# Reordering the distance-mask build after the LRU projection, and splitting the final RMS norm between VectorE and ScalarE

A Trainium2 kernel in raw Bass, reviewed for correctness before it was run.

## The reference

~~~python
import math
import jax, jax.numpy as jnp
from jax import lax
import numpy as np
D_MODEL = 2048
BATCH = 1
SEQ = 256
DEPTH = 1
ATTN_HEADS = 16
HEAD_DIM = 128
ATTN_W = ATTN_HEADS * HEAD_DIM
DILATED_GROUPS = ((128, 1), (512, 4), (2048, 16))
BLK = 128
LRU_W = D_MODEL
LRU_HEADS = 16
LRU_BLK = LRU_W // LRU_HEADS
CONV_W = 4
LRU_C = 8.0
D_FF = 4 * D_MODEL
EPS = 1e-6
IN_SPLITS = (ATTN_W, ATTN_W, ATTN_W, LRU_W, LRU_W, D_MODEL, D_MODEL)
IN_COLS = sum(IN_SPLITS)
kernel_name = "hybrid_dilated_attn_rglru_gated_block"
def rms_norm(x, g):
    xf = x.astype(jnp.float32)
    y = xf * lax.rsqrt(jnp.mean(xf * xf, axis=-1, keepdims=True) + EPS)
    return (y * g.astype(jnp.float32)).astype(x.dtype)
def alibi_slopes(n_heads):
    return 2.0 ** (-8.0 * jnp.arange(1, n_heads + 1, dtype=jnp.float32) / n_heads)
def dilated_group_attention(q, k, v, slopes, window, dilation):
    b, s, h, dh = q.shape
    d = dilation
    span = window // d
    u_len = s // d
    n_blk = -(-u_len // BLK)
    u_pad = n_blk * BLK
    qs = q.reshape(b, u_len, d, h, dh)
    ks = k.reshape(b, u_len, d, h, dh)
    vs = v.reshape(b, u_len, d, h, dh)
    qb = jnp.pad(qs, ((0, 0), (0, u_pad - u_len), (0, 0), (0, 0), (0, 0))).reshape(b, n_blk, BLK, d, h, dh)
    pad_kv = ((0, 0), (BLK, u_pad - u_len), (0, 0), (0, 0), (0, 0))
    kp = jnp.pad(ks, pad_kv).reshape(b, n_blk + 1, BLK, d, h, dh)
    vp = jnp.pad(vs, pad_kv).reshape(b, n_blk + 1, BLK, d, h, dh)
    kwin = jnp.concatenate([kp[:, :-1], kp[:, 1:]], axis=2)
    vwin = jnp.concatenate([vp[:, :-1], vp[:, 1:]], axis=2)
    scores = jnp.einsum('bnqrhe,bnkrhe->bnrhqk', qb, kwin).astype(jnp.float32) * (HEAD_DIM ** -0.5)
    i = jnp.arange(BLK)[:, None]
    j = jnp.arange(2 * BLK)[None, :]
    diff = BLK + i - j
    band = (diff >= 0) & (diff <= span)
    n_idx = jnp.arange(n_blk)[:, None, None]
    valid = band[None] & ((n_idx - 1) * BLK + j[None] >= 0)
    bias = -(slopes * d)[:, None, None] * diff.astype(jnp.float32)[None]
    scores = scores + bias[None, None, None]
    scores = jnp.where(valid[None, :, None, None], scores, -jnp.inf)
    m = jnp.max(scores, axis=-1, keepdims=True)
    p = jnp.exp(scores - m)
    l = jnp.sum(p, axis=-1)
    o = jnp.einsum('bnrhqk,bnkrhe->bnqrhe', p.astype(v.dtype), vwin).astype(jnp.float32)
    l_t = jnp.transpose(l, (0, 1, 4, 2, 3))
    o = o / l_t[..., None]
    lse = jnp.transpose(m[..., 0] + jnp.log(l), (0, 1, 4, 2, 3))
    o = o.reshape(b, u_pad, d, h, dh)[:, :u_len].reshape(b, s, h, dh)
    lse = lse.reshape(b, u_pad, d, h)[:, :u_len].reshape(b, s, h)
    return o, lse
def dilated_attention(q, k, v):
    b, s, _ = q.shape
    q = q.reshape(b, s, ATTN_HEADS, HEAD_DIM)
    k = k.reshape(b, s, ATTN_HEADS, HEAD_DIM)
    v = v.reshape(b, s, ATTN_HEADS, HEAD_DIM)
    slopes = alibi_slopes(ATTN_HEADS)
    outs, lses = [], []
    for window, dilation in DILATED_GROUPS:
        o, lse = dilated_group_attention(q, k, v, slopes, window, dilation)
        outs.append(o)
        lses.append(lse)
    w = jax.nn.softmax(jnp.stack(lses, axis=0), axis=0)
    out = jnp.sum(w[..., None] * jnp.stack(outs, axis=0), axis=0)
    return out.reshape(b, s, ATTN_W).astype(q.dtype)
def rg_lru_branch(xr, gate, conv_w, conv_b, wa, ba, wx, bx, lam):
    b, s, c = xr.shape
    xc = lax.conv_general_dilated(
        xr, conv_w.reshape(CONV_W, 1, c).astype(xr.dtype), window_strides=(1,),
        padding=[(CONV_W - 1, 0)], dimension_numbers=('NWC', 'WIO', 'NWC'),
        feature_group_count=c) + conv_b
    xh = xc.reshape(b, s, LRU_HEADS, LRU_BLK)
    r = jax.nn.sigmoid((jnp.einsum('bshi,hij->bshj', xh, wa).reshape(b, s, c) + ba).astype(jnp.float32))
    ig = jax.nn.sigmoid((jnp.einsum('bshi,hij->bshj', xh, wx).reshape(b, s, c) + bx).astype(jnp.float32))
    log_a = -LRU_C * r * jax.nn.softplus(-lam.astype(jnp.float32))
    a = jnp.exp(log_a)
    mult = jnp.sqrt(-jnp.expm1(2.0 * log_a))
    u = mult * (ig * xc.astype(jnp.float32))
    def combine(c1, c2):
        a1, b1 = c1
        a2, b2 = c2
        return a1 * a2, a2 * b1 + b2
    _, hseq = lax.associative_scan(combine, (a, u), axis=1)
    return (hseq * jax.nn.gelu(gate.astype(jnp.float32))).astype(xr.dtype)
def setup_inputs(seed: int = 0) -> dict:
    key = jax.random.key(seed)
    ks = jax.random.split(key, 20)
    f32 = jnp.float32
    nrm = lambda k, shape, scale: jax.random.normal(k, shape, f32) * scale
    a8 = jax.random.uniform(ks[9], (DEPTH, LRU_W), f32, 0.9, 0.999)
    a_base = a8 ** (1.0 / LRU_C)
    lru_lambda = jnp.log(a_base) - jnp.log1p(-a_base)
    return {
        "x": jax.random.normal(ks[0], (BATCH, SEQ, D_MODEL), f32),
        "norm_mix_g": 1.0 + nrm(ks[1], (DEPTH, D_MODEL), 0.02),
        "w_in": nrm(ks[2], (DEPTH, D_MODEL, IN_COLS), D_MODEL ** -0.5),
        "conv_w": nrm(ks[3], (DEPTH, CONV_W, LRU_W), CONV_W ** -0.5),
        "conv_b": nrm(ks[4], (DEPTH, LRU_W), 0.02),
        "lru_wa": nrm(ks[5], (DEPTH, LRU_HEADS, LRU_BLK, LRU_BLK), LRU_BLK ** -0.5),
        "lru_ba": nrm(ks[6], (DEPTH, LRU_W), 0.02),
        "lru_wx": nrm(ks[7], (DEPTH, LRU_HEADS, LRU_BLK, LRU_BLK), LRU_BLK ** -0.5),
        "lru_bx": nrm(ks[8], (DEPTH, LRU_W), 0.02),
        "lru_lambda": lru_lambda,
        "w_proj_attn": nrm(ks[10], (DEPTH, ATTN_W, D_MODEL), ATTN_W ** -0.5),
        "w_proj_lru": nrm(ks[11], (DEPTH, LRU_W, D_MODEL), LRU_W ** -0.5),
        "w_out": nrm(ks[12], (DEPTH, D_MODEL, D_MODEL), D_MODEL ** -0.5),
        "norm_mlp_g": 1.0 + nrm(ks[13], (DEPTH, D_MODEL), 0.02),
        "w_up": nrm(ks[14], (DEPTH, D_MODEL, D_FF), D_MODEL ** -0.5),
        "w_down": nrm(ks[15], (DEPTH, D_FF, D_MODEL), D_FF ** -0.5),
        "norm_final_g": 1.0 + nrm(ks[16], (D_MODEL,), 0.02),
    }
def reference(x, norm_mix_g, w_in, conv_w, conv_b, lru_wa, lru_ba, lru_wx, lru_bx, lru_lambda,
              w_proj_attn, w_proj_lru, w_out, norm_mlp_g, w_up, w_down, norm_final_g):
    h = x
    split_idx = list(np.cumsum(IN_SPLITS)[:-1])
    for l in range(DEPTH):
        xn = rms_norm(h, norm_mix_g[l])
        proj = jnp.einsum('bsd,dc->bsc', xn, w_in[l])
        q, k, v, xr, xg, g_attn, g_lru = jnp.split(proj, split_idx, axis=-1)
        y_attn = dilated_attention(q, k, v)
        y_lru = rg_lru_branch(xr, xg, conv_w[l], conv_b[l], lru_wa[l], lru_ba[l],
                              lru_wx[l], lru_bx[l], lru_lambda[l])
        merged = (jax.nn.sigmoid(g_attn) * jnp.einsum('bsc,cd->bsd', y_attn, w_proj_attn[l])
                  + jax.nn.sigmoid(g_lru) * jnp.einsum('bsc,cd->bsd', y_lru, w_proj_lru[l]))
        h = h + jnp.einsum('bsd,de->bse', merged, w_out[l])
        hn = rms_norm(h, norm_mlp_g[l])
        hid = jnp.square(jax.nn.relu(jnp.einsum('bsd,df->bsf', hn, w_up[l])))
        h = h + jnp.einsum('bsf,fd->bsd', hid, w_down[l])
    return rms_norm(h, norm_final_g)
_drawn_inputs = setup_inputs
def setup_inputs(seed=0):
    import zlib
    import numpy as np
    out = dict(_drawn_inputs(seed))
    spreads = {}
    factors = {'norm_mix_g': 6.105,
     'lru_ba': 23.549,
     'lru_bx': 8.0,
     'norm_mlp_g': 10.848,
     'norm_final_g': 8.467,
     'conv_b': 3.692}
    for name, (base, spread) in spreads.items():
        noise = np.random.default_rng([zlib.crc32(name.encode()), seed]).standard_normal(out[name].shape)
        drawn = base * np.exp(spread * noise) if base else spread * noise
        out[name] = __import__('jax').numpy.asarray(drawn.astype(out[name].dtype))
    for name, factor in factors.items():
        out[name] = (out[name] * factor).astype(out[name].dtype)
    return out
~~~

## The kernel before

This version passed the check below.

Parts that the change does not touch are left out, as marked.

~~~python
from contextlib import ExitStack
import concourse.bass as bass
from concourse import mybir
F32 = mybir.dt.float32
F32R = mybir.dt.float32r
I32 = mybir.dt.int32
ALU = mybir.AluOpType
ACT = mybir.ActivationFunctionType
AX_X = mybir.AxisListType.X
ds = bass.ds
P = 128
SEQ = 256
TB = SEQ // P
D = 2048
KT = D // P
NC = 512
COLS = D // NC
HC = NC // P
CHUNKS = 8
CK = KT // CHUNKS
RING = 4
AHEAD = RING
F = 4 * D
GROUPS = F // D
CONV_W = 4
PAD = CONV_W - 1
HEADS = 16
QK_SCALE = float(P) ** -0.5
LRU_C = 8.0
EPS = 1e-6
MASKED = -1e30
U_LRU = 0
U_PLRU = U_LRU + 3 * COLS
U_ATT = U_PLRU + COLS
U_PATT = U_ATT + 4 * COLS
U_OUT = U_PATT + COLS
U_MLP = U_OUT + COLS
T_X = 0
T_LRU = T_X + COLS
T_ATT = T_LRU + 2 * COLS
T_MERGE = T_ATT + 2 * COLS
T_H = T_MERGE + COLS
T_HID = T_H + COLS
SCRATCH = 3 * HC * SEQ + (HC + 2) * 3 * P
ROWS = ["conv0", "conv1", "conv2", "conv3", "norm_mlp_g", "conv_b", "lru_ba", "lru_bx", "lru_lambda"]
COL = {name: KT * n for n, name in enumerate(ROWS)}
SPLIT_CREDIT = CHUNKS
FREE = 1
class Chain:
    def __init__(self, eng, sem):
        self.eng, self.sem, self.n, self.offset = eng, sem, 0, 0
    def link(self, instruction):
        self.n += 1
        instruction.then_inc(self.sem, 1)
        self.eng.wait_ge(self.sem, self.n + self.offset)
    def enter(self, i, per):
        self.start, self.per, self.offset = self.n, per, i * per
# ... lines 58 to 60 left out
def build(nc, x, norm_mix_g, w_in, conv_w, conv_b, lru_wa, lru_ba, lru_wx, lru_bx, lru_lambda,
          w_proj_attn, w_proj_lru, w_out, norm_mlp_g, w_up, w_down, norm_final_g, out):
    with ExitStack() as ctx:
        def sb(name, shape, dt=F32):
            return ctx.enter_context(nc.sbuf_tensor(name, shape, dt))
        def sem(name):
            return ctx.enter_context(nc.semaphore(name))
# ... lines 68 to 98 left out
        ROW = SEQ + 8
# ... lines 100 to 114 left out
        acc = [[ctx.enter_context(nc.psum_tensor(f"acc{p}{t}", [P, NC], F32)) for t in range(TB)] for p in range(2)]
        aux = [ctx.enter_context(nc.psum_tensor(f"aux{n}", [P, NC], F32)) for n in range(4)]
# ... lines 117 to 123 left out
        gain_landed, gain_turned, gain_ready = sem("gain_landed"), sem("gain_turned"), sem("gain_ready")
        prm_landed, gf_landed, gate_w_landed, stored = sem("prm_landed"), sem("gf_landed"), sem("gate_w_landed"), sem("stored")
        id_zero, id_ready, iota_ready, slopes_ready, masks_ready = (
            sem(n) for n in ("id_zero", "id_ready", "iota_ready", "slopes_ready", "masks_ready"))
        prm_turned, prm_ready, abs_ready, exp_l_ready, lru_prm_ready = (
            sem(n) for n in ("prm_turned", "prm_ready", "abs_ready", "exp_l_ready", "lru_prm_ready"))
        squares_ready, var_ready, root_ready, rnorm_ready = (
            sem(n) for n in ("squares_ready", "var_ready", "root_ready", "rnorm_ready"))
        block_ready, pe_turned, turned_act, turned_dve = (sem(n) for n in ("block_ready", "pe_turned", "turned_act", "turned_dve"))
        conv_begun, xc_ready, gates_done, gates_read, r_ready, a_ready = (
            sem(n) for n in ("conv_begun", "xc_ready", "gates_done", "gates_read", "r_ready", "a_ready"))
        a_sq_ready, m2_ready, root_gelu, lru_y, lru_y_hi, lru_y_lo = (
            sem(n) for n in ("a_sq_ready", "m2_ready", "root_gelu", "lru_y", "lru_y_hi", "lru_y_lo"))
        scores_done, max_ready, exp_done, p_ready, pt_done, pt_read, pv_done, y_hi, y_lo = (
            sem(n) for n in ("scores_done", "max_ready", "exp_done", "p_ready", "pt_done", "pt_read", "pv_done", "y_hi", "y_lo"))
        final_ready = sem("final_ready")
        shares_ready = sem("shares_ready")
        dve_chain, pool_chain = sem("dve_chain"), sem("pool_chain")
        Q, K, V, XR, XG, GA, GL = (n * D for n in range(7))
        def value(unit, per_unit, add):
            base, i, per = unit
            return per_unit * base + add + i * (per_unit * per)
        def pair(unit):
            return unit[0] % 2
        def read_out(unit):
            base, i, per = unit
            assert per % 2 == 0
            return FREE + base // 2 + 1 + i * (per // 2)
        def mlp_groups(eng, group):
            group((U_MLP, 0, 0), T_HID, first=True)
            with eng.Fori(0, GROUPS - 2) as i:
# ... lines 155 to 158 left out
        def _(sp):
            def load_unit(unit, w, row, col):
                for j in range(CHUNKS):
                    sp.wait_ge(lo_ready, value(unit, CHUNKS, j + 1))
                    src = w[ds(row + j * CK * P, CK * P), ds(col, NC)].rearrange("(k p) n -> p k n", p=P)
                    sp.dma_start(raw[:, j], src).then_inc(raw_landed[j], 16)
            xv = x[0].rearrange("(b p) n -> p b n", p=P)
            for c in range(COLS):
                sp.dma_start(resid[:, :, c * NC:(c + 1) * NC], xv[:, :, c * NC:(c + 1) * NC]).then_inc(x_landed[c], 16)
            with sp.Fori(0, COLS // 2) as i:
                for half in range(2):
                    for n, part in enumerate((XR, XG, GL)):
                        load_unit((U_LRU + 3 * half + n, i, 6), w_in[0], 0, part + half * NC + i * (2 * NC))
                        if half == 0 and n == 0:
                            sp.wait_ge(gates_done, FREE + i * (2 * HC))
                            for hh in range(2):
                                for g, w in enumerate((lru_wa, lru_wx)):
                                    src = w[0, ds(i * (2 * HC) + hh * HC, HC)].rearrange("b i j -> i b j")
                                    sp.dma_start(gate_w[:, hh, :, g, :], src).then_inc(gate_w_landed, 16)
            with sp.Fori(0, COLS // 2) as i:
                for n in range(2):
                    load_unit((U_PLRU + n, i, 2), w_proj_lru[0], 0, n * NC + i * (2 * NC))
            with sp.Fori(0, COLS) as i:
                for n, part in enumerate((Q, K, V, GA)):
                    load_unit((U_ATT + n, i, 4), w_in[0], 0, part + i * NC)
            for c in range(COLS):
                load_unit((U_PATT + c, 0, 0), w_proj_attn[0], 0, c * NC)
            for c in range(COLS):
                load_unit((U_OUT + c, 0, 0), w_out[0], 0, c * NC)
            sp.wait_ge(block_ready, COLS)
            sp.dma_start(merged[:, 0, :], norm_final_g.rearrange("(a n) -> a n", a=1).broadcast_to([P, D])).then_inc(gf_landed, 16)
            with sp.Fori(0, GROUPS) as i:
                for n in range(COLS):
                    load_unit((U_MLP + n, i, 2 * COLS), w_up[0], 0, n * NC + i * D)
                for n in range(COLS):
                    load_unit((U_MLP + COLS + n, i, 2 * COLS), w_down[0], i * D, n * NC)
            ov = out[0].rearrange("(b p) n -> p b n", p=P)
            for c in range(COLS):
                sp.wait_ge(final_ready, c + 1)
                sp.dma_start(ov[:, :, c * NC:(c + 1) * NC], resid[:, :, c * NC:(c + 1) * NC]).then_inc(stored, 16)
            sp.wait_ge(stored, 16 * COLS)
        @block.gpsimd
        def _(pool):
            for buffer_free in (gates_done, gates_read, lru_y_lo, scores_done, pv_done, m2_ready, pt_done, y_lo,
                                *acc_free[0], *acc_free[1]):
                pool.sem_inc(buffer_free, FREE)
            nc.gpsimd.memset(ident[:, :], 0.0).then_inc(id_zero, 1)
            pool.wait_ge(id_zero, 1)
            nc.gpsimd.affine_select(out=ident[:, :], in_=ident[:, :], compare_op=ALU.not_equal, fill=1.0,
                                    base=0, pattern=[[-1, P]], channel_multiplier=1).then_inc(id_ready, 1)
            pool.dma_start(prm_rows[0:CONV_W * KT, 0, :], conv_w[0].rearrange("w (k p) -> (w k) p", p=P)).then_inc(prm_landed, 16)
            for n, src in enumerate((norm_mlp_g, conv_b, lru_ba, lru_bx, lru_lambda)):
                r = (CONV_W + n) * KT
                pool.dma_start(prm_rows[r % P:r % P + KT, r // P, :],
                               src[0].rearrange("(k p) -> k p", p=P)).then_inc(prm_landed, 16)
            for h in range(HEADS):
                last = nc.gpsimd.memset(slopes[:, h:h + 1], 2.0 ** (-8.0 * (h + 1) / HEADS))
            last.then_inc(slopes_ready, 1)
            link = Chain(pool, pool_chain).link
            e, s, s2, p = (small[:, n, :] for n in (1, 2, 3, 4))
# ... lines 219 to 235 left out
            with pool.Fori(0, COLS) as c:
                pool.wait_ge(a_ready, c + 1)
                nc.gpsimd.tensor_tensor(a_sq, aa, aa, ALU.mult).then_inc(a_sq_ready, 1)
            pool.wait_ge(lru_y_lo, FREE + COLS)
            for n, base in enumerate((0, P, 0)):
                nc.gpsimd.iota(dist_i[:, n * P:(n + 1) * P], pattern=[[-1, P]], base=base,
                               channel_multiplier=1).then_inc(iota_ready, 1)
        @block.tensor
        def _(pe):
            def chunks(unit, first, last, hi, lo):
                for j in range(first, last):
                    pe.wait_ge(lo_ready, value(unit, CHUNKS, j + 1 + SPLIT_CREDIT))
                    for b in range(TB):
                        if j == 0:
                            pe.wait_ge(acc_free[pair(unit)][b], read_out(unit) - 1)
                        for kk in range(CK):
                            k = j * CK + kk
# ... lines 253 to 269 left out
            def block_turn(number, unit, dve_reads):
                for b in range(TB):
                    pe.wait_ge(acc_free[pair(unit)][b], read_out(unit))
                turn(number, block_n, dve_reads)
            A, B = (bufa_hi, bufa_lo), (bufb_hi, bufb_lo)
            pe.wait_ge(id_ready, 1)
            pe.wait_ge(gain_landed, 16)
            nc.tensor.transpose(acc[1][0][:, 0:KT], gain_rows[:, :], ident[0:KT, 0:KT]).then_inc(gain_turned, 1)
            for c in range(COLS):
                pe.wait_ge(x_landed[c], 16)
# ... lines 280 to 432 left out
        def _(act):
# ... lines 434 to 442 left out
            def block_out(unit, turn, factor):
# ... lines 444 to 446 left out
                nc.scalar.activation(block_n[:, 0, :], acc[pair(unit)][0][:, :], ACT.Copy,
                                     scale=rnorm[:, factor, 0:1]).then_inc(acc_free[pair(unit)][0], 1)
            def turn_hi(turn, dst, tile0, scale=1.0, gain=None, bank0=0):
                for b in range(2):
                    act.wait_ge(pe_turned, turn * 2 + b + 1)
                    if gain is None:
                        n = tile0 + 2 * b
                        nc.scalar.activation(dst[:, n:n + 2, :], aux[b][:, :].rearrange("p (k t) -> p k t", k=2),
                                             ACT.Copy, scale=scale).then_inc(turned_act, 1)
                    else:
                        for k in range(2):
                            n = tile0 + 2 * b + k
                            last = nc.scalar.activation(dst[:, n, :], aux[bank0 + b][:, k * SEQ:(k + 1) * SEQ], ACT.Copy,
                                                        scale=gain[:, n:n + 1])
                        last.then_inc(turned_act, 1)
            def turn_copy(turn, dst):
                act.wait_ge(pe_turned, turn * 2 + 1)
                nc.scalar.activation(dst[:, 0:2], aux[0][:, :].rearrange("p (k t) -> p k t", k=2), ACT.Copy).then_inc(turned_act, 2)
            def root(n):
                act.wait_ge(var_ready, n)
# ... lines 467 to 472 left out
            for b in range(TB):
                nc.scalar.activation(merged[:, b, :], resid[:, b, :], ACT.Square,
                                     accum_out=sumsq[:, 0, b:b + 1]).then_inc(squares_ready, 1)
            act.wait_ge(prm_ready, 1)
            nc.scalar.activation(small[:, 0, :], prm[:, COL["lru_lambda"]:COL["lru_lambda"] + KT], ACT.Abs).then_inc(abs_ready, 1)
            act.wait_ge(abs_ready, 1)
            nc.scalar.activation(small[:, 1, :], small[:, 0, :], ACT.Exp, scale=-1.0).then_inc(exp_l_ready, 1)
            root(1)
            with act.Fori(0, COLS // 2) as i:
                for half in range(2):
# ... lines 483 to 489 left out
                    cast(xg, 4, 5)
                    act.wait_ge(lru_y_lo, FREE + col)
                    turn_copy(turn, xr_pad[:, :, 8:ROW])
                    act.wait_ge(turned_act, turn * 2 + 2)
                    act.wait_ge(turned_dve, 2 * T_LRU + 2 + 2 * half + i * 4)
                    for b in range(HC):
                        last = nc.scalar.activation(xc[:, b, :], xr_pad[:, b, 8:ROW], ACT.Identity,
                                                    scale=prm[:, ds(COL["conv3"] + b + blk, 1)],
                                                    bias=prm[:, ds(COL["conv_b"] + b + blk, 1)])
                    last.then_inc(conv_begun, 1)
                    cast(xg, 5, 10)
                    act.wait_ge(lru_prm_ready, 1)
                    for b in range(HC):
                        act.wait_ge(gates_done, FREE + blk + b + 1)
                        nc.scalar.activation(rr[:, b, :], aux[2 + b % 2][:, 0:SEQ], ACT.Exp, scale=-1.0,
                                             bias=neg_ba[:, ds(blk + b, 1)])
                        nc.scalar.activation(ti[:, b, :], aux[2 + b % 2][:, SEQ:2 * SEQ], ACT.Tanh, scale=0.5,
                                             bias=half_bx[:, ds(blk + b, 1)]).then_inc(gates_read, 1)
                        if b == 1:
                            cast(xg, 10, 11)
# ... lines 510 to 512 left out
                    for b in range(HC):
                        act.wait_ge(r_ready, blk + b + 1)
                        nc.scalar.activation(aa[:, b, :], rr[:, b, :], ACT.Exp, scale=c_sp[:, 0, ds(blk + b, 1)])
                        last = nc.scalar.activation(rr[:, b, :], rr[:, b, :], ACT.Tanh, scale=c_sp[:, 1, ds(blk + b, 1)])
                    last.then_inc(a_ready, 1)
                    cast(gl, 6, 8)
                    act.wait_ge(m2_ready, FREE + col + 1)
                    nc.scalar.activation(rr, rr, ACT.Sqrt).then_inc(root_gelu, 1)
                    for b in range(2):
                        act.wait_ge(pe_turned, turn * 2 + 3 + b)
                        nc.scalar.activation(xc[:, 2 * b:2 * b + 2, :], aux[b][:, :].rearrange("p (k t) -> p k t", k=2),
                                             ACT.Gelu_apprx_tanh).then_inc(turned_act, 1)
                    cast(gl, 8, 11)
                    act.wait_ge(lru_y, col + 1)
                    nc.scalar.activation(bufb_hi[:, ds(blk, HC), :], ti, ACT.Copy).then_inc(lru_y_hi, 1)
                    acc_done(gl)
                    for b in range(TB):
                        nc.scalar.activation(merged[:, b, ds(half * NC + i * (2 * NC), NC)], acc[pair(gl)][b][:, :], ACT.Tanh,
                                             scale=rnorm[:, 2, b:b + 1]).then_inc(acc_free[pair(gl)][b], 1)
                    cast(gl, 11, 12)
            with act.Fori(0, COLS // 2) as i:
                for n in range(2):
                    cast((U_PLRU + n, i, 2), 4, 12)
            act.wait_ge(masks_ready, 1)
            with act.Fori(0, COLS) as i:
                q, k, v, ga = ((U_ATT + n, i, 4) for n in range(4))
                turn = T_ATT + i * 2
                head = i * HC
                def exps(h):
                    act.wait_ge(max_ready, head + h + 1)
                    nc.scalar.activation(pr[:, h, 0:P], pr[:, h, 0:P], ACT.Exp, bias=negmax[:, h, 0:1])
                    nc.scalar.activation(pr[:, h, P:3 * P], pr[:, h, P:3 * P], ACT.Exp,
                                         bias=negmax[:, h, 1:2]).then_inc(exp_done, 1)
                def probs_out(h):
                    act.wait_ge(pt_done, FREE + head + h + 1)
                    act.wait_ge(pv_done, FREE + head + max(h - 1, 0))
                    nc.scalar.activation(pr_t[:, h % 2, :], head_bank(h)[:, 0:3 * P], ACT.Copy).then_inc(pt_read, 1)
                def y_out(h):
                    act.wait_ge(pv_done, FREE + head + h + 1)
                    nc.scalar.activation(bufb_hi[:, ds(head + h, 1), :], head_bank(h)[:, 0:SEQ].rearrange("p (k t) -> p k t", k=1),
                                         ACT.Copy).then_inc(y_hi, 1)
                cast(q, 4, 11)
                block_out(q, turn, 1)
                cast(q, 11, 12)
                cast(k, 4, 5)
                act.wait_ge(scores_done, FREE + head)
                turn_copy(turn, q_t)
                cast(k, 5, 11)
                block_out(k, turn + 1, 0)
                cast(k, 11, 12)
                cast(v, 4, 5)
                turn_copy(turn + 1, k_t)
                cast(v, 5, 9)
                exps(0)
                cast(v, 9, 10)
                exps(1)
                cast(v, 10, 11)
                exps(2)
                acc_done(v)
                act.wait_ge(pv_done, FREE + head)
                nc.scalar.activation(v_n[:, 0, :], acc[pair(v)][0][:, :], ACT.Copy,
                                     scale=rnorm[:, 0, 0:1]).then_inc(acc_free[pair(v)][0], 1)
                cast(v, 11, 12)
                exps(3)
# ... lines 577 to 592 left out
                for b in range(TB):
                    nc.scalar.activation(gate_a[:, b, ds(i * NC, NC)], acc[pair(ga)][b][:, :], ACT.Tanh,
                                         scale=rnorm[:, 2, b:b + 1]).then_inc(acc_free[pair(ga)][b], 1)
                cast(ga, 11, 12)
            for c in range(COLS):
# ... lines 598 to 602 left out
            for c in range(COLS):
# ... lines 604 to 610 left out
                for b in range(TB):
                    act.wait_ge(acc_free[pair(unit)][b], read_out(unit))
                    nc.scalar.activation(block_n[:, b, :], resid[:, b, c * NC:(c + 1) * NC], ACT.Square,
                                         accum_out=sumsq[:, 1, b * COLS + c:b * COLS + c + 1]).then_inc(squares_ready, 1)
            def group(unit0, turn0, first=False, last=False):
                base, i, per = unit0
                for n in range(COLS):
# ... lines 618 to 626 left out
                    if first and n == 0:
                        act.wait_ge(rnorm_ready, 2)
                    act.wait_ge(pe_turned, turn0 * 2 + 2 * n)
                    for b in range(TB):
                        nc.scalar.activation(block_n[:, b, :], acc[pair(unit)][b][:, :], ACT.Relu,
                                             scale=rnorm[:, 3, b:b + 1]).then_inc(acc_free[pair(unit)][b], 1)
                    cast(unit, 11, 12)
                for n in range(COLS):
                    unit = (base + COLS + n, i, per)
                    cast(unit, 4, 5)
                    if n == 0:
                        turn_hi(turn0 + (COLS - 1), bufa_hi, HC * (COLS - 1))
                    cast(unit, 5, 8 if last and n == COLS - 1 else 12)
                    if last:
                        for b in range(TB):
                            act.wait_ge(acc_free[pair(unit)][b], read_out(unit))
                            nc.scalar.activation(block_n[:, b, :], resid[:, b, n * NC:(n + 1) * NC], ACT.Square,
                                                 accum_out=sumsq[:, 0, b * COLS + n:b * COLS + n + 1]).then_inc(squares_ready, 1)
            mlp_groups(act, group)
            root(3)
        @block.vector
        def _(dve):
            chain = Chain(dve, dve_chain)
            link = chain.link
            def split(unit, first, last):
                for ch in range(first, last):
                    j = ch % CHUNKS
                    dve.wait_ge(hi_ready, value(unit, CHUNKS, ch + 1))
                    nc.vector.tensor_tensor(w_lo[:, j % RING], raw[:, j], w_hi[:, j % RING].bitcast(F32),
                                            ALU.subtract).then_inc(lo_ready, 1)
            def acc_done(unit):
                dve.wait_ge(chunks_multiplied, value(unit, CHUNKS, CHUNKS))
            def block_out(unit, turn, factor):
                acc_done(unit)
                dve.wait_ge(pe_turned, turn * 2)
                nc.vector.tensor_scalar(block_n[:, 1, :], acc[pair(unit)][1][:, :], rnorm[:, factor, 1:2], None,
                                        ALU.mult).then_inc(acc_free[pair(unit)][1], 1)
            def turn_lo(turn, dst_lo, dst_hi, tile0, scale=1.0, gain=None, bank0=0):
                for b in range(2):
                    dve.wait_ge(turned_act, turn * 2 + b + 1)
# ... lines 667 to 671 left out
                    else:
                        for k in range(2):
                            n = tile0 + 2 * b + k
                            last = nc.vector.scalar_tensor_tensor(
                                out=dst_lo[:, n, :], in0=aux[bank0 + b][:, k * SEQ:(k + 1) * SEQ], scalar=gain[:, n:n + 1],
                                in1=dst_hi[:, n, :].bitcast(F32), op0=ALU.mult, op1=ALU.subtract)
                        last.then_inc(turned_dve, 1)
            def turn_copy(turn, dst):
                dve.wait_ge(pe_turned, turn * 2 + 2)
                nc.vector.tensor_copy(dst[:, 2:4], aux[1][:, :].rearrange("p (k t) -> p k t", k=2)).then_inc(turned_dve, 2)
            def variance(squares, total):
                dve.wait_ge(squares_ready, squares)
                link(nc.vector.tensor_reduce(rtmp[:, 0, :], total, AX_X, ALU.add))
                nc.vector.tensor_scalar(rtmp[:, 0, :], rtmp[:, 0, :], 1.0 / D, EPS, ALU.mult, ALU.add).then_inc(var_ready, 1)
            def rsqrt(n, dst):
                dve.wait_ge(root_ready, n)
                link(nc.vector.reciprocal(rtmp[:, 2, :], rtmp[:, 1, :]))
# ... lines 689 to 693 left out
            dve.wait_ge(gain_turned, 1)
            nc.vector.tensor_copy(mix_gain[:, :], acc[1][0][:, 0:KT]).then_inc(gain_ready, 1)
            dve.wait_ge(gain_ready, 1)
            for c in range(COLS):
                turn_lo(T_X + c, bufa_lo, bufa_hi, HC * c, gain=mix_gain, bank0=2 * (c % 2))
                split((0, 0, 0), c, c + 1)
            dve.wait_ge(prm_turned, 1)
            nc.vector.tensor_copy(prm[:, :], acc[1][1][:, 0:len(ROWS) * KT]).then_inc(prm_ready, 1)
            variance(TB, sumsq[:, 0, 0:TB].rearrange("p (b c) -> p b c", c=1))
            dve.wait_ge(exp_l_ready, 1)
# ... lines 704 to 706 left out
            nc.vector.tensor_scalar(rnorm[:, 1, :], rnorm[:, 0, :], QK_SCALE, None, ALU.mult)
            nc.vector.tensor_scalar(rnorm[:, 2, :], rnorm[:, 0, :], 0.5, None, ALU.mult).then_inc(rnorm_ready, 1)
            with dve.Fori(0, COLS // 2) as i:
                chain.enter(i, 2 * 10)
                for half in range(2):
# ... lines 712 to 717 left out
                    split(xr, 11, 12)
                    dve.wait_ge(m2_ready, FREE + col)
                    link(nc.vector.memset(xr_pad[:, :, 8 - PAD:8], 0.0))
                    split(xg, 4, 5)
# ... lines 722 to 736 left out
                    for b in range(HC):
                        dve.wait_ge(gates_read, FREE + blk + b + 1)
                        link(nc.vector.tensor_scalar(rr[:, b, :], rr[:, b, :], 1.0, None, ALU.add))
                        nc.vector.reciprocal(rr[:, b, :], rr[:, b, :]).then_inc(r_ready, 1)
# ... lines 741 to 748 left out
                                                   op1=ALU.mult).then_inc(m2_ready, 1)
                    split(gl, 6, 9)
                    dve.wait_ge(root_gelu, col + 1)
                    link(nc.vector.scalar_tensor_tensor(out=ti, in0=ti, scalar=0.5, in1=rr, op0=ALU.mult, op1=ALU.mult))
                    for b in range(HC):
                        last = nc.vector.tensor_tensor_scan(rr[:, b, :], aa[:, b, :], ti[:, b, :], 0.0, ALU.mult, ALU.add)
                    link(last)
                    dve.wait_ge(turned_act, turn * 2 + 4)
                    nc.vector.tensor_tensor(ti, rr, xc, ALU.mult).then_inc(lru_y, 1)
                    split(gl, 9, 11)
                    dve.wait_ge(lru_y_hi, col + 1)
                    nc.vector.tensor_tensor(bufb_lo[:, ds(blk, HC), :], ti, bufb_hi[:, ds(blk, HC), :].bitcast(F32),
                                            ALU.subtract).then_inc(lru_y_lo, 1)
                    split(gl, 11, 12)
                chain.leave(COLS // 2)
            dve.wait_ge(iota_ready, 3)
            link(nc.vector.tensor_scalar(bits_i, dist_i, 3, None, ALU.bitwise_and))
            link(nc.vector.tensor_scalar(mask_a, bits_i, 0.0, None, ALU.is_equal))
            link(nc.vector.tensor_scalar(bits_i, dist_i, 15, None, ALU.bitwise_and))
            link(nc.vector.tensor_scalar(mask_b, bits_i, 0.0, None, ALU.is_equal))
            link(nc.vector.tensor_tensor(mask_a, mask_a, mask_b, ALU.add))
            link(nc.vector.tensor_copy(mask_c, dist_i))
            link(nc.vector.tensor_scalar(mask_b, mask_c, float(P), None, ALU.is_le))
            link(nc.vector.tensor_tensor(mask_a, mask_a, mask_b, ALU.add))
            link(nc.vector.tensor_scalar(mask_b, mask_c, 0.0, None, ALU.is_ge))
            link(nc.vector.tensor_tensor(count[:, :], mask_a, mask_b, ALU.mult))
            link(nc.vector.tensor_scalar(mask_b, count[:, :], 0.0, MASKED, ALU.is_equal, ALU.mult))
            nc.vector.tensor_tensor(dist[:, :], mask_b, mask_c, ALU.subtract).then_inc(masks_ready, 1)
            for b in range(TB):
                dve.wait_ge(acc_free[1][b], FREE + U_PLRU // 2)
            with dve.Fori(0, COLS // 2) as i:
                for n in range(2):
                    unit = (U_PLRU + n, i, 2)
                    split(unit, 4, 11)
                    acc_done(unit)
                    for b in range(TB):
                        part = merged[:, b, ds(n * NC + i * (2 * NC), NC)]
                        nc.vector.scalar_tensor_tensor(out=part, in0=part, scalar=1.0, in1=acc[pair(unit)][b][:, :],
                                                       op0=ALU.add, op1=ALU.mult).then_inc(acc_free[pair(unit)][b], 1)
                    split(unit, 11, 12)
            dve.wait_ge(slopes_ready, 1)
            dve.wait_ge(masks_ready, 1)
            with dve.Fori(0, COLS) as i:
                chain.enter(i, HC * 4)
                q, k, v, ga = ((U_ATT + n, i, 4) for n in range(4))
                turn = T_ATT + i * 2
                head = i * HC
                def bias_and_max(h):
                    dve.wait_ge(scores_done, FREE + head + h + 1)
                    dve.wait_ge(pt_done, FREE + head)
                    link(nc.vector.scalar_tensor_tensor(out=pr[:, h, :], in0=dist[:, :], scalar=slopes[:, ds(head + h, 1)],
                                                        in1=head_bank(h)[:, 0:3 * P], op0=ALU.mult, op1=ALU.add))
                    nc.vector.tensor_reduce(negmax[:, h, 0:1], pr[:, h, 0:P], AX_X, ALU.max)
                    link(nc.vector.tensor_reduce(negmax[:, h, 1:2], pr[:, h, P:3 * P], AX_X, ALU.max))
                    nc.vector.tensor_scalar(negmax[:, h, :], negmax[:, h, :], -1.0, None, ALU.mult).then_inc(max_ready, 1)
                def normalise(h):
                    dve.wait_ge(exp_done, head + h + 1)
# ... lines 806 to 814 left out
                def y_rest(h):
                    dve.wait_ge(y_hi, head + h + 1)
                    nc.vector.tensor_tensor(bufb_lo[:, ds(head + h, 1), :], head_bank(h)[:, 0:SEQ].rearrange("p (k t) -> p k t", k=1),
                                            bufb_hi[:, ds(head + h, 1), :].bitcast(F32), ALU.subtract).then_inc(y_lo, 1)
                split(q, 4, 11)
                block_out(q, turn, 1)
                split(q, 11, 12)
                split(k, 4, 5)
                dve.wait_ge(scores_done, FREE + head)
                turn_copy(turn, q_t)
                split(k, 5, 11)
# ... lines 826 to 839 left out
                acc_done(v)
                dve.wait_ge(pv_done, FREE + head)
                nc.vector.tensor_scalar(v_n[:, 1, :], acc[pair(v)][1][:, :], rnorm[:, 0, 1:2], None,
                                        ALU.mult).then_inc(acc_free[pair(v)][1], 1)
                split(v, 11, 12)
                normalise(2)
# ... lines 846 to 857 left out
            for b in range(TB):
                dve.wait_ge(acc_free[1][b], FREE + U_PATT // 2)
            for c in range(COLS):
                unit = (U_PATT + c, 0, 0)
# ... lines 862 to 867 left out
                for b in range(TB):
                    nc.vector.scalar_tensor_tensor(out=block_n[:, b, :], in0=gate_a[:, b, c * NC:(c + 1) * NC], scalar=1.0,
                                                   in1=acc[pair(unit)][b][:, :], op0=ALU.add,
                                                   op1=ALU.mult).then_inc(acc_free[pair(unit)][b], 1)
                for b in range(TB):
                    dve.wait_ge(acc_free[pair(unit)][b], read_out(unit))
                    last = nc.vector.tensor_tensor(block_n[:, b, :], block_n[:, b, :], merged[:, b, c * NC:(c + 1) * NC], ALU.add)
                last.then_inc(block_ready, 1)
                split(unit, 11, 12)
            def add_to_resid(unit, n):
                acc_done(unit)
                for b in range(TB):
                    part = resid[:, b, n * NC:(n + 1) * NC]
                    nc.vector.tensor_tensor(part, part, acc[pair(unit)][b][:, :], ALU.add).then_inc(acc_free[pair(unit)][b], 1)
            for c in range(COLS):
                unit = (U_OUT + c, 0, 0)
# ... lines 884 to 890 left out
                split(unit, 11, 12)
            def group(unit0, turn0, first=False, last=False):
                base, i, per = unit0
                for n in range(COLS):
# ... lines 895 to 899 left out
                    elif first:
                        turn_lo(T_HID - 1, bufb_lo, bufb_hi, HC * (COLS - 1), gain=mlp_gain)
                        variance(TB + TB * COLS, sumsq[:, 1, :].rearrange("p (b c) -> p b c", c=COLS))
                        split(unit, 5, 8)
                        rsqrt(2, rnorm[:, 3, :]).then_inc(rnorm_ready, 1)
                        split(unit, 8, 11)
                    else:
                        split(unit, 5, 11)
                    for b in range(TB):
                        dve.wait_ge(acc_free[pair(unit)][b], read_out(unit))
                        last_sq = nc.vector.tensor_tensor(block_n[:, b, :], block_n[:, b, :], block_n[:, b, :], ALU.mult)
                    last_sq.then_inc(block_ready, 1)
                    split(unit, 11, 12)
                for n in range(COLS):
                    unit = (base + COLS + n, i, per)
                    split(unit, 4, 5)
                    if n == 0:
                        turn_lo(turn0 + (COLS - 1), bufa_lo, bufa_hi, HC * (COLS - 1))
                    ends = last and n == COLS - 1
                    split(unit, 5, 8 if ends else 11)
                    add_to_resid(unit, n)
                    if not ends:
                        split(unit, 11, 12)
            mlp_groups(dve, group)
            variance(TB + 2 * TB * COLS, sumsq[:, 0, :].rearrange("p (b c) -> p b c", c=COLS))
            link(rsqrt(3, rnorm[:, 4, :]))
            dve.wait_ge(gf_landed, 16)
            for c in range(COLS):
                for b in range(TB):
                    part = resid[:, b, c * NC:(c + 1) * NC]
                    fin = nc.vector.scalar_tensor_tensor(out=part, in0=part, scalar=rnorm[:, 4, b:b + 1],
                                                         in1=merged[:, 0, c * NC:(c + 1) * NC], op0=ALU.mult, op1=ALU.mult)
                fin.then_inc(final_ready, 1)
_INS = ["x", "norm_mix_g", "w_in", "conv_w", "conv_b", "lru_wa", "lru_ba", "lru_wx", "lru_bx", "lru_lambda",
        "w_proj_attn", "w_proj_lru", "w_out", "norm_mlp_g", "w_up", "w_down", "norm_final_g"]
def kernel(**inputs):
    import numpy as _np
    import concourse.bacc as _bacc
    from concourse.bass_utils import run_bass_kernel_spmd as _run
    nc = _bacc.Bacc("TRN2", target_bir_lowering=False, num_devices=1)
    arrays, args = {}, []
    for name in _INS:
        a = _np.ascontiguousarray(inputs[name])
        arrays[f"in_{name}"] = a
        args.append(nc.dram_tensor(f"in_{name}", a.shape, mybir.dt.from_np(a.dtype), kind="ExternalInput").ap())
    args.append(nc.dram_tensor("out", (1, SEQ, D), F32, kind="ExternalOutput").ap())
    build(nc, *args)
    r = _run(nc, [arrays], core_ids=[0])
    return r.results[0]["out"]
~~~

## The change

The mask arithmetic on VectorE moves behind the LRU projection loop, so that TensorE's projection matmuls are not held up by a dozen chained vector operations. ScalarE's wait for the masks moves to just before its first write into the attention scratch. At the tail, each residual block is multiplied by `norm_final_g` as soon as its squares have been taken, inside the last MLP group. After the last reciprocal root only one per-row scaling remains; ScalarE does it for row block 0 and VectorE for row block 1, and SP stores a column block once both are done.

~~~diff
--- before.py
+++ after.py
@@ -18,9 +18,8 @@
 HC = NC // P
 CHUNKS = 8
 CK = KT // CHUNKS
 RING = 4
-AHEAD = RING
 F = 4 * D
 GROUPS = F // D
 CONV_W = 4
 PAD = CONV_W - 1
@@ -135,9 +134,9 @@
         a_sq_ready, m2_ready, root_gelu, lru_y, lru_y_hi, lru_y_lo = (
             sem(n) for n in ("a_sq_ready", "m2_ready", "root_gelu", "lru_y", "lru_y_hi", "lru_y_lo"))
         scores_done, max_ready, exp_done, p_ready, pt_done, pt_read, pv_done, y_hi, y_lo = (
             sem(n) for n in ("scores_done", "max_ready", "exp_done", "p_ready", "pt_done", "pt_read", "pv_done", "y_hi", "y_lo"))
-        final_ready = sem("final_ready")
+        gained, final_act, final_dve = sem("gained"), sem("final_act"), sem("final_dve")
         shares_ready = sem("shares_ready")
         dve_chain, pool_chain = sem("dve_chain"), sem("pool_chain")
         Q, K, V, XR, XG, GA, GL = (n * D for n in range(7))
         def value(unit, per_unit, add):
@@ -193,9 +192,10 @@
                 for n in range(COLS):
                     load_unit((U_MLP + COLS + n, i, 2 * COLS), w_down[0], i * D, n * NC)
             ov = out[0].rearrange("(b p) n -> p b n", p=P)
             for c in range(COLS):
-                sp.wait_ge(final_ready, c + 1)
+                sp.wait_ge(final_act, c + 1)
+                sp.wait_ge(final_dve, c + 1)
                 sp.dma_start(ov[:, :, c * NC:(c + 1) * NC], resid[:, :, c * NC:(c + 1) * NC]).then_inc(stored, 16)
             sp.wait_ge(stored, 16 * COLS)
         @block.gpsimd
         def _(pool):
@@ -532,9 +532,8 @@
                     cast(gl, 11, 12)
             with act.Fori(0, COLS // 2) as i:
                 for n in range(2):
                     cast((U_PLRU + n, i, 2), 4, 12)
-            act.wait_ge(masks_ready, 1)
             with act.Fori(0, COLS) as i:
                 q, k, v, ga = ((U_ATT + n, i, 4) for n in range(4))
                 turn = T_ATT + i * 2
                 head = i * HC
@@ -554,8 +553,9 @@
                 cast(q, 4, 11)
                 block_out(q, turn, 1)
                 cast(q, 11, 12)
                 cast(k, 4, 5)
+                act.wait_ge(masks_ready, 1)
                 act.wait_ge(scores_done, FREE + head)
                 turn_copy(turn, q_t)
                 cast(k, 5, 11)
                 block_out(k, turn + 1, 0)
@@ -643,8 +643,13 @@
                             nc.scalar.activation(block_n[:, b, :], resid[:, b, n * NC:(n + 1) * NC], ACT.Square,
                                                  accum_out=sumsq[:, 0, b * COLS + n:b * COLS + n + 1]).then_inc(squares_ready, 1)
             mlp_groups(act, group)
             root(3)
+            act.wait_ge(rnorm_ready, 3)
+            act.wait_ge(gained, COLS)
+            for c in range(COLS):
+                part = resid[:, 0, c * NC:(c + 1) * NC]
+                nc.scalar.activation(part, part, ACT.Copy, scale=rnorm[:, 4, 0:1]).then_inc(final_act, 1)
         @block.vector
         def _(dve):
             chain = Chain(dve, dve_chain)
             link = chain.link
@@ -760,8 +765,20 @@
                     nc.vector.tensor_tensor(bufb_lo[:, ds(blk, HC), :], ti, bufb_hi[:, ds(blk, HC), :].bitcast(F32),
                                             ALU.subtract).then_inc(lru_y_lo, 1)
                     split(gl, 11, 12)
                 chain.leave(COLS // 2)
+            for b in range(TB):
+                dve.wait_ge(acc_free[1][b], FREE + U_PLRU // 2)
+            with dve.Fori(0, COLS // 2) as i:
+                for n in range(2):
+                    unit = (U_PLRU + n, i, 2)
+                    split(unit, 4, 11)
+                    acc_done(unit)
+                    for b in range(TB):
+                        part = merged[:, b, ds(n * NC + i * (2 * NC), NC)]
+                        nc.vector.scalar_tensor_tensor(out=part, in0=part, scalar=1.0, in1=acc[pair(unit)][b][:, :],
+                                                       op0=ALU.add, op1=ALU.mult).then_inc(acc_free[pair(unit)][b], 1)
+                    split(unit, 11, 12)
             dve.wait_ge(iota_ready, 3)
             link(nc.vector.tensor_scalar(bits_i, dist_i, 3, None, ALU.bitwise_and))
             link(nc.vector.tensor_scalar(mask_a, bits_i, 0.0, None, ALU.is_equal))
             link(nc.vector.tensor_scalar(bits_i, dist_i, 15, None, ALU.bitwise_and))
@@ -773,20 +790,8 @@
             link(nc.vector.tensor_scalar(mask_b, mask_c, 0.0, None, ALU.is_ge))
             link(nc.vector.tensor_tensor(count[:, :], mask_a, mask_b, ALU.mult))
             link(nc.vector.tensor_scalar(mask_b, count[:, :], 0.0, MASKED, ALU.is_equal, ALU.mult))
             nc.vector.tensor_tensor(dist[:, :], mask_b, mask_c, ALU.subtract).then_inc(masks_ready, 1)
-            for b in range(TB):
-                dve.wait_ge(acc_free[1][b], FREE + U_PLRU // 2)
-            with dve.Fori(0, COLS // 2) as i:
-                for n in range(2):
-                    unit = (U_PLRU + n, i, 2)
-                    split(unit, 4, 11)
-                    acc_done(unit)
-                    for b in range(TB):
-                        part = merged[:, b, ds(n * NC + i * (2 * NC), NC)]
-                        nc.vector.scalar_tensor_tensor(out=part, in0=part, scalar=1.0, in1=acc[pair(unit)][b][:, :],
-                                                       op0=ALU.add, op1=ALU.mult).then_inc(acc_free[pair(unit)][b], 1)
-                    split(unit, 11, 12)
             dve.wait_ge(slopes_ready, 1)
             dve.wait_ge(masks_ready, 1)
             with dve.Fori(0, COLS) as i:
                 chain.enter(i, HC * 4)
@@ -919,18 +924,23 @@
                     split(unit, 5, 8 if ends else 11)
                     add_to_resid(unit, n)
                     if not ends:
                         split(unit, 11, 12)
+                    if last:
+                        dve.wait_ge(gf_landed, 16)
+                        for b in range(TB):
+                            dve.wait_ge(squares_ready, TB * (1 + COLS + n) + b + 1)
+                            part = resid[:, b, n * NC:(n + 1) * NC]
+                            last_gain = nc.vector.tensor_tensor(part, part, merged[:, 0, n * NC:(n + 1) * NC], ALU.mult)
+                        last_gain.then_inc(gained, 1)
             mlp_groups(dve, group)
             variance(TB + 2 * TB * COLS, sumsq[:, 0, :].rearrange("p (b c) -> p b c", c=COLS))
-            link(rsqrt(3, rnorm[:, 4, :]))
-            dve.wait_ge(gf_landed, 16)
-            for c in range(COLS):
-                for b in range(TB):
-                    part = resid[:, b, c * NC:(c + 1) * NC]
-                    fin = nc.vector.scalar_tensor_tensor(out=part, in0=part, scalar=rnorm[:, 4, b:b + 1],
-                                                         in1=merged[:, 0, c * NC:(c + 1) * NC], op0=ALU.mult, op1=ALU.mult)
-                fin.then_inc(final_ready, 1)
+            rsqrt(3, rnorm[:, 4, :]).then_inc(rnorm_ready, 1)
+            dve.wait_ge(rnorm_ready, 3)
+            dve.wait_ge(gained, COLS)
+            for c in range(COLS):
+                part = resid[:, 1, c * NC:(c + 1) * NC]
+                nc.vector.tensor_scalar(part, part, rnorm[:, 4, 1:2], None, ALU.mult).then_inc(final_dve, 1)
 _INS = ["x", "norm_mix_g", "w_in", "conv_w", "conv_b", "lru_wa", "lru_ba", "lru_wx", "lru_bx", "lru_lambda",
         "w_proj_attn", "w_proj_lru", "w_out", "norm_mlp_g", "w_up", "w_down", "norm_final_g"]
 def kernel(**inputs):
     import numpy as _np
~~~

## The check

The check is the build for the chip, then a run in the instruction-level simulator with its race detector on. The run must end, and the outputs must be finite and agree with the reference within bounds. The ways it can end:

A. it passes
B. a data race: two accesses to the same memory (SBUF, PSUM or DRAM) that nothing orders, a PSUM bank conflict among them
C. a semaphore race: a wait that different increments can meet, or an increment or clear that is not ordered with a wait and can change what the wait sees
D. deadlock or hang: instructions wait on each other for ever, whether the build finds the cycle, the simulator stops, or the run times out
E. NaN or inf turns up in an output or on the way
F. wrong values: finite, but they differ from the reference by more than the check allows
G. a read of memory that was never written or still holds another tile's data, or an access out of bounds
H. the build refuses the kernel: no space, an operand or instruction that the hardware rules do not allow, or a check of the builder such as low-precision accumulation
I. the chip stops the program with an error

## The review, before the run

**Gain multiply against the squares (riskiest).** VectorE overwrites `resid[:, b, n]` in place, while ScalarE must first read the value without the gain for `sumsq`. The order is `dve.wait_ge(squares_ready, TB * (1 + COLS + n) + b + 1)`. Earlier increments are 2 from the first norm and 8 from the `w_out` phase. The last group's first square is therefore number 11, and the formula gives 2·5+0+1 = 11 for n=0, b=0. For n=3, b=1 it gives 18, which is also what `variance(TB + 2 * TB * COLS, ...)` waits for. Only ScalarE increments this semaphore, in that order.

The same wait covers VectorE's read after its own write. ScalarE's square waits for `acc_free`, which `add_to_resid` increments.

**Deadlock from that wait.** VectorE now stalls on ScalarE within the last group.
- For n<3, ScalarE squares after `cast(unit, 5, 12)`. Chunk index 11 reuses ring slot 3, so it needs this unit's chunk 7 multiplied. VectorE has already passed `acc_done(unit)` and `split(unit, 11, 12)`, so that cast is complete.
- ScalarE's remaining wait is `acc_free`, already incremented by `add_to_resid`.
- The raw load of the next unit's chunk 3 needs only this unit's chunk 3 split, which is done.
- For n=3 both sides stop at 8 and ScalarE goes straight to the squares. No cycle.

**`merged[:, 0, :]` holding the gain.** SP loads it after `block_ready` reaches COLS, when the attention projection has finished reading `merged`. It is queued ahead of the MLP loads. `dve.wait_ge(gf_landed, 16)` now precedes the earlier reads.

**Final scaling.** `gained` is incremented once per n, on the b=1 multiply, so it reaches 4. The b=0 multiply precedes it on the same in-order engine, the pattern `block_ready` already uses. `rnorm_ready` was 1 after the first norm and 2 after the MLP norm; `rsqrt(3, ...)` makes it 3. Both engines wait for 3 and for `gained` ≥ COLS.

VectorE's self-wait is needed: the Trainium skill's page "VectorE: DVE Perf Modes" says a per-partition scalar just produced on that engine can be read stale without a semaphore. ScalarE's `root(3)` precedes its wait for 3, so the handshake is acyclic.

**Stores.** SP waits for `final_act` and `final_dve`, each ≥ c+1; each rises to 4. The engines write disjoint halves of `resid`, and a store reads only its finished columns. No `final_ready` use is left in the visible code.

**Mask move.** `dist_i` must survive the projection loop. That loop touches `merged`, the weight ring, `bufb` and the accumulators, all live around the old mask position too, so the temporaries cannot share them. `SCRATCH` is sized exactly as `q_t`, `k_t`, `v_n` (3·HC·SEQ) plus `pr`, `pr_t` ((HC+2)·3·P), so `block_n` lies outside it.

Before its moved wait, ScalarE only casts weights and writes `block_n[:, 0, :]`. Its first scratch write is `turn_copy(turn, q_t)`, directly after `act.wait_ge(masks_ready, 1)`. VectorE keeps its own wait before the attention loop. Waiting for 1 on every trip is harmless.

The projection loop has no `link`, so the chain's running count is unchanged by the move. The first four Q chunks are split before the masks, and there VectorE waits only for `iota_ready` and its own chain, so TensorE and ScalarE cannot block VectorE there.

**Other checks.** `last_gain` does not shadow the `last` argument. `ACT.Copy` with a pointer scale is already used in `block_out`. Shapes and dtypes are all F32 [P, NC]. `(h·g)·r` differs from the old order only by rounding. Two more semaphores net fit easily.

**Least trust.** The scratch aliases, and any use of the deleted `AHEAD`, sit in lines not shown. The visible code uses literal 4s and `RING`, so the deletion looks like dead code.

A 92%, B 3%, C 1%, D 1%, E 0.5%, F 1%, G 0.5%, H 1%, I 0%.

Forecast: A.

## The result

The version passed the check.

## Which parts matter

Each of these was run through the same check:

- the change without its part at lines 558 to 647 (from `act.wait_ge(scores_done, FREE + head)`) of the kernel before: deadlocked ("DeadlockException: Deadlock detected! / simulate(): machine quiescent with 5 timeline(s) still parked — deadlock: /   core 0 I-11604: parked on SemWait { wait: SyncWait { sync_type: semaphore, id: 97, ant_name: Some("barrier_Pool_Activation_PE_DVE_SP_release"), wait_mode: sem_ge_imm, wait_value: Some(1), wait_reg: None }, receive_overhead_ns: 4 }")

## Why

**The gain multiply cannot overtake the square.** In the last group VectorE overwrites `resid` in place, while ScalarE must first square the ungained value. The order is `dve.wait_ge(squares_ready, TB * (1 + COLS + n) + b + 1)`.

Earlier increments number 2 from the first norm and 8 from the `w_out` phase. The last group's squares are therefore numbers 11 to 18, and the waits run from 11 (n=0, b=0) to 18 (n=3, b=1). Without the `1 +`, the first wait would be 9. Ten increments already exist by then, so the multiply could run before the square and nothing would order the two (not run).

The same wait covers VectorE's earlier write of the same bytes. ScalarE's square waits for `acc_free`, which `add_to_resid` increments.

**That wait closes no cycle.** For n<3 it stands after `add_to_resid` and `split(unit, 11, 12)`. ScalarE's square stands after `cast(unit, 5, 12)`, and its remaining wait is met by `add_to_resid`. For n=3 both engines stop at 8, so nothing further is cast or split before the square.

**The last scaling reads finished data.** `rnorm_ready` is 1 after the first norm, 2 after the MLP norm and 3 after `rsqrt(3, rnorm[:, 4, :]).then_inc(rnorm_ready, 1)`. `gained` rises once per column block, to 4. Both engines wait for 3 and for COLS, so neither scales before the gains and the root are in. On ScalarE `root(3)` stands before the wait for 3, and on VectorE that root stands before the increment, so the exchange is acyclic. The engines write `resid[:, 0, ...]` and `resid[:, 1, ...]`, which are disjoint.

**The stores need both halves.** SP waits for `final_act` and `final_dve` at c+1, and each rises to 4. The run with a part left out bears on this. That part holds the insertions on ScalarE: the moved `act.wait_ge(masks_ready, 1)` and the final scaling.

Without it nothing increments `final_act`. In code order SP reaches `sp.wait_ge(final_act, c + 1)` at c=0 with value 1, before any store. The holder would have been ScalarE after `root(3)`, but there its code ends. The result was "Deadlock detected!" with five timelines parked. The one printed wait is on a barrier's release, which fits engines that have finished and wait for SP at the end. The text does not name SP's own wait, so that step is read from the code.

**The mask move keeps the chain and the accumulators in step.** The moved loop has no `link`, so the chain's count is unchanged. Its guard, `dve.wait_ge(acc_free[1][b], FREE + U_PLRU // 2)`, moved with it. The value is 1 + 6 = 7, reached when ScalarE has read unit 11 into `merged`. Besides its own chain, the mask build waits only for `iota_ready`, which GpSimd raises after its wait for `lru_y_lo`, so that wait needs nothing from the projection loop that VectorE now runs first.

`dist_i` must now survive the projection loop. The loop writes `merged` and the `w_lo` ring, both of which already held live data at the old mask position. The pass agrees with that.

**Not settled.** The two ScalarE insertions were removed together, and the missing `final_act` alone explains the deadlock. So no run shows what the mask wait does by itself. It may be redundant at its new place. VectorE's first `block_out` of the attention loop stands after its own `dve.wait_ge(masks_ready, 1)`, and `block_turn` on TensorE waits for `acc_free` of both row blocks before the turn that `turn_copy` awaits. The calls of `block_turn` and the scratch aliases are in lines left out.

## On a chip

`gained` is attached only to the second multiply of each pair, so ScalarE's read of row block 0 rests on VectorE finishing its instructions in order. The Trainium skill's page "VectorE: DVE Perf Modes" reports that one intervening VectorE instruction removed stale reads on the same engine, but it gives no measurement for another engine reading, so the pass leaves that to a run on a chip.

## The review in hindsight

The forecast was right. The deciding step was the numbered check of `squares_ready`: 2 + 8 earlier increments, so waits of 11 to 18 match the last group's squares one by one. The walk through `cast` and `split` then showed that VectorE's new stall on ScalarE cannot close a loop.

The review also counted `final_act` to 4, and the deadlock of the run with ScalarE's insertions removed is consistent with SP depending on those increments.

One point could be sharper. The review rests the order of ScalarE's first scratch write on the moved mask wait alone. VectorE's in-order `block_out` and TensorE's `acc_free` wait seem to give the same order through `pe_turned`. That does not change the verdict.

## What to carry to other kernels

When an in-place update moves ahead of a reduction's end, number every earlier increment of the semaphore it waits on, across all phases, and check that the first wait equals the exact increment of the read it must follow. When a final step is split over two engines, check that each engine increments what the store awaits: here, with ScalarE's share and its moved mask wait left out, the kernel deadlocked. When setup code moves past a loop, check that its inputs survive that loop and that the guards the loop needs move with it.
